# A change to a kernel

A Trainium2 kernel in raw Bass. Each change is traced through the code before it is run; then its result is given, and at the end why.

## The inputs

From the reference program:

~~~python
D_MODEL = 1024
BATCH = 1
SEQ = 512
DEPTH = 2
GRID_W = 64
CTX_LEN = 256
N_EVEN = (DEPTH + 1) // 2
N_ODD = DEPTH // 2
MLA_HEADS = 8
MLA_Q_RANK = 384
MLA_KV_RANK = 256
MLA_NOPE = 64
MLA_ROPE = 32
MLA_V = 64
MLA_QK = MLA_NOPE + MLA_ROPE
GQA_HEADS = 8
GQA_KV_HEADS = 2
GQA_DIM = 64
EVEN_SPLITS = (MLA_Q_RANK, MLA_KV_RANK, MLA_ROPE, GQA_HEADS * GQA_DIM,
               GQA_KV_HEADS * GQA_DIM, GQA_KV_HEADS * GQA_DIM)
EVEN_IN = sum(EVEN_SPLITS)
EVEN_MIX = MLA_HEADS * MLA_V + GQA_HEADS * GQA_DIM
MLSTM_HEADS = 8
MLSTM_QK = 64
MLSTM_V = 128
MLSTM_CONV = 3
MLSTM_CHUNK = 64
ODD_SPLITS = (2 * MLSTM_HEADS * MLSTM_QK, MLSTM_HEADS * MLSTM_V, MLSTM_HEADS * MLSTM_V, 4 * MLSTM_HEADS)
ODD_IN = sum(ODD_SPLITS)
D_FF = 2816
FFN_CONV = 3
Q_BLOCK = 128
ROPE_THETA = 10000.0
EPS = 1e-6
HEAD_DIM = 64
ATTN_HEADS = 8
KV_HEADS = 2
Q_PER_KV = ATTN_HEADS // KV_HEADS
ATTN_WIDTH = ATTN_HEADS * HEAD_DIM
KV_WIDTH = KV_HEADS * HEAD_DIM
WINDOW = 128
BLOCK = 128
def setup_inputs(seed=0):
    out = dict(first_inputs(seed))
    for name, value in second_inputs(seed + 1).items():
        if name != "x":
            out[name + "_2"] = value
    return out
def setup_inputs(seed=0):
    import zlib
    import numpy as np
    out = dict(_drawn_inputs(seed))
    spreads = {}
    factors = {'norm1_g': 4.199,
     'norm2_g': 2.668,
     'ffn_conv_b': 8.0,
     'mla_qa_g': 8.0,
     'mla_w_qb': 2.957,
     'mla_kva_g': 8.0,
     'mla_q_g': 8.0,
     'mla_k_g': 8.0,
     'gqa_q_g': 8.0,
     'gqa_k_g': 8.0,
     'ml_conv_b': 40.434,
     'ml_out_g': 6.998,
     'b_mod_2': 3.332,
     'g_post_2': 8.046,
     'sink_2': 24.367,
     'conv_b_2': 8.0}
    for name, (base, spread) in spreads.items():
        noise = np.random.default_rng([zlib.crc32(name.encode()), seed]).standard_normal(out[name].shape)
        drawn = base * np.exp(spread * noise) if base else spread * noise
        out[name] = __import__('jax').numpy.asarray(drawn.astype(out[name].dtype))
    for name, factor in factors.items():
        out[name] = (out[name] * factor).astype(out[name].dtype)
    return out
~~~

## The kernel

This version passes the check below. Parts that the changes do not touch are left out, as marked.

~~~python
from contextlib import ExitStack
import numpy as np
import concourse.bass as bass
from concourse import mybir
F32 = mybir.dt.float32
F32R = mybir.dt.float32r
ALU = mybir.AluOpType
AF = mybir.ActivationFunctionType
AX = mybir.AxisListType.X
P = 128
D = 1024
KD = D // P
CTX, LAT = 256, 512
# ... lines 14 to 36 left out
NO_PRODUCT = ("ada", "mod", "modsum")
# ... lines 38 to 45 left out
        self.pair = None
# ... lines 47 to 206 left out
def numbered():
    ph = plan()
    for a, p in zip(ph, ph[1:]):
        if p[0] == "norm" and a[0] == "jobs":
            last = a[1][0:KD] if p[1]["id"] == "a1" else [j for j in a[1] if j.kind not in NO_PRODUCT][-KD:]
# ... lines 212 to 236 left out
        self.at, self.known, self.sems = {}, False, {}
# ... lines 238 to 245 left out
    def wait_ge(self, sem, value):
        if value > self.seen.get(id(sem), 0):
            self.eng.wait_ge(sem, value)
            self.seen[id(sem)] = value
    def own(self):
        return self.steps.sems[self.name], self.count
    def mark(self, *key):
        self.count += 1
        self.also(*key)
        return self.steps.sems[self.name], 1
# ... lines 256 to 258 left out
def build_program(nc, dram, step):
# ... lines 260 to 264 left out
    ctx = ExitStack()
# ... lines 266 to 269 left out
    X = sb("X", [P, KD, TOK], 0)
# ... lines 271 to 277 left out
    T = [sb(f"T{i}", [P, TOK], 173 + 3 * i)[:, :] for i in range(6)]
    TR = sb("TR", [P, 4, LAT], 191)
    rope = {"G": (TR[:, 0, :], TR[:, 1, :]), "M": (TR[:, 2, :], TR[:, 3, :])}
    CONST = sb("CONST", [P, 7, P], 199)
    IDENT, ONES, BLK64, ROTG, ROTM, GE, LE = (CONST[:, i, :] for i in range(7))
# ... lines 283 to 286 left out
    STAT = sb("STAT", [P, 64], rest + 0.0625)
# ... lines 288 to 295 left out
    PAB = STAT[:, 0:16].rearrange("p (s k) -> p s k", s=2)
# ... lines 297 to 307 left out
    PTE = [sb(f"PTE{i}", [P, 6, 4, P], 104 + 12 * i) for i in range(2)]
# ... lines 309 to 335 left out
    PTW = [sb(f"PTW{i}", [P, 5, 4, P], 24 + 24 * i) for i in range(2)]
    OSG = sb("OSG", [P, 4, TOK], 158)
    SQC = sb("SQC", [P, KD, CTX], 158)
    BAND = sb("BAND", [P, 4, P], 188, F32R)
    FV = sb("FV", [P, 6, 512], 104)
    FTT = sb("FTT", [P, 2, TOK], 116)
    DFL = [sb(f"DFL{i}", [P, 4, LAT], 36 + 24 * i) for i in range(2)]
    DFC = sb("DFC", [P, 2, 2, CTX], 44)
    DFW = sb("DFW", [P, 4, P], 68)
    YB = sb("YB", [P, KD, TOK], 104)
    ring_of = dict(CQ=CQ, CKV=CKV, GQ=GQ, GK=GK, VG=VG, MQ=MQ, VM=VM, SQT=SQT, SK=SK, SV=SV, GA=GA,
                   UF=UF, SGF=SGF, CV=CV)
    pairs = [ctx.enter_context(nc.psum_tensor(f"pair{i}", [P, D], F32)) for i in range(3)]
    side = [ctx.enter_context(nc.psum_tensor(f"side{i}", [P, LAT], F32)) for i in range(2)]
    def sem(name):
        return ctx.enter_context(nc.semaphore(name))
    step.sems = {n: sem(n) for n in ("pe_done", "act_done", "dve_done", "pool_done")}
    w_loaded = [sem(f"w_loaded{i}") for i in range(NRING)]
    params_loaded = sem("params_loaded")
    consts_loaded = sem("consts_loaded")
    rope_loaded = sem("rope_loaded")
    x_loaded = [sem(f"x_loaded{k}") for k in range(KD)]
    ctx_reloaded = sem("ctx_reloaded")
    dft_loaded = sem("dft_loaded")
    stored = sem("stored")
    mod_loaded = [sem(f"mod_loaded{i}") for i in range(4)]
    block = ctx.enter_context(nc.Block())
# ... lines 363 to 380 left out
    def attn_pairs(which):
        pairs_of = []
        def pair(**kw):
            kw["b"], kw["r"] = len(pairs_of) // 2, len(pairs_of) % 2
            kw["nt"] = kw["L"] // P
            kw["wide"] = kw["L"] + (kw["sink"] is not None)
            pairs_of.append(kw)
        if which == "even":
            for hp in range(HEADS // 2):
                for qt in range(6):
                    L = CTX if qt < 2 else TOK
                    pair(q=[MQ[:, 2 * hp + s, qt * P:qt * P + P] for s in range(2)], L=L, mask=None, sink=None, split=False,
                         k=[(0, L, [MK[:, 2 * hp + s, 0:L] for s in range(2)])], out=(hp, qt),
                         v=[[VM[:, i, (2 * hp + s) * 64:(2 * hp + s) * 64 + 64] for i in range(L // P)] for s in range(2)])
            for qt in range(6):
                L = CTX if qt < 2 else TOK
                for j in range(4):
                    pair(q=[GQ[64 * s:64 * s + 64, j, qt * P:qt * P + P] for s in range(2)], L=L, mask=None, sink=None, split=True,
                         k=[(0, L, [GK[64 * s:64 * s + 64, 0, 0:L] for s in range(2)])], out=(j, qt),
                         v=[[VG[:, i, 64 * s:64 * s + 64] for i in range(L // P)] for s in range(2)])
        else:
            l = int(which[3])
            t0 = 0 if l == 0 else CTX
            for qt in range(t0 // P, 6):
# ... lines 405 to 408 left out
                ks, mask = [], None
                if own:
                    first = [1 if i < qt else 2 for i in beside]
                    mask = BAND[:, first[0]:first[-1] + 1, :]
# ... lines 413 to 416 left out
                for j in range(4):
                    c = l * HEADS + j
                    sinks = [SINKR[:, 3, c + 4 * s:c + 4 * s + 2] for s in range(2)]
                    pair(q=[SQT[64 * s:64 * s + 64, j, qt * P - t0:qt * P - t0 + P] for s in range(2)], k=ks, L=len(tiles) * P,
                         mask=mask, sink=sinks, split=True, out=(j, qt),
                         v=[[SV[:, i, 64 * s:64 * s + 64] for i in tiles] for s in range(2)])
        return pairs_of
    def attn_half(x, half):
        first = x["nt"] - x["nt"] // 2
# ... lines 426 to 431 stand in the diff
    def attn_out():
        return side[0][:, 0:2 * P]
    def ln_exp(act, dst, src, dim, key):
        n = dst.shape[0]
        act.wait_ge(*act.own())
        nc.scalar.activation(dst, src, AF.Ln, bias=EPSC[0:n, :], scale=1.0 / dim).then_inc(*act.mark(*(key + ("ln",))))
        act.wait_ge(*act.own())
        nc.scalar.activation(dst, dst, AF.Exp, scale=-0.5).then_inc(*act.mark(*(key)))
# ... lines 440 to 457 left out
    def state_psum(d, t):
        n = 4 * d + t
        bank = (pairs[2][:, 0:LAT], pairs[2][:, LAT:D], side[1][:, :])[n // 3]
        return bank[:, n % 3 * (P + 1):(n % 3 + 1) * (P + 1)]
# ... lines 462 to 467 left out
    def score_psum(h):
        return side[0][:, :] if h % 2 else pairs[1][:, LAT:D]
# ... lines 470 to 498 left out
    def mlstm_pe(pe, mm, take, free):
        for bank in (0, 1, 2, "side0", "side1"):
# ... lines 501 to 520 left out
        def falls(i, d):
            if (i, d) != (0, 0):
                pe.wait_ge(*step("fallread", i - (d == 0), 1 - d))
            spread(side[0], i, d, AROW[:, 0:LAT]).then_inc(*pe.mark("ma", i, d))
# ... lines 525 to 552 left out
        def negmax(h):
            for d in range(2):
                bank = pairs[2][:, d * LAT:d * LAT + LAT]
# ... lines 556 to 562 left out
                mm(bank, MBAND[:, 0, :], MBAND[:, 1 + d, :].unsqueeze(1).to_broadcast([P, 4, P]), start=False, stop=True).then_inc(*pe.mark("mnm", h, d))
        def scores(h):
            i, a = h // 2, 64 * (h % 2)
            if h == 0:
                pe.wait_ge(*step("kw", 3, 1))
            if h == 1:
                pe.wait_ge(*step("fallread", 3, 1))
            if h >= 2:
                pe.wait_ge(*step("weighed", h - 2, 1))
            for j in range(4):
                ins = mm(score_psum(h)[:, j * P:j * P + P], LK[a:a + 64, i, CTX + j * P:CTX + j * P + P], LQ[a:a + 64, i, j * P:j * P + P], start=True, stop=True)
            ins.then_inc(*pe.mark("ms", h))
# ... lines 575 to 589 left out
        def turn(h):
            pe.wait_ge(*step("hscaled", h))
            if h == 0:
                pe.wait_ge(*step("chain", 3))
            else:
                pe.wait_ge(*step("hmul", h - 1))
            for j in range(4):
                ins = nc.tensor.transpose(side[1][:, j * P:j * P + P], HX[:, h, j * P:j * P + P], IDENT)
            ins.then_inc(*pe.mark("mt", h))
# ... lines 599 to 610 left out
        free[0] = free[1] = [("mixed", n), ("weighed", n - 1, 1)]
        free[2] = [("decay", n, d) for d in range(2)]
# ... lines 613 to 617 left out
    def gate_rows_act(act, A):
# ... lines 619 to 621 left out
        A(W[:, 0:CTX], G[:, 0:CTX], AF.Exp, bias=STAT[:, 8:9]).then_inc(*act.mark())
        for j in range(4):
            c = CTX + j * P
            A(W[:, c:c + P], G[:, c:c + P], AF.Exp, bias=STAT[:, 4 + j:5 + j]).then_inc(*act.mark())
        act.also("wrows")
        for j in range(4):
            A(AROW[:, j * P:j * P + P], nM[:, CTX + j * P:CTX + j * P + P], AF.Exp, bias=STAT[:, 12 + j:13 + j]).then_inc(*act.mark())
        A(AROW[:, LAT:LAT + 4], STAT[:, 16:20], AF.Exp).then_inc(*act.mark("arows"))
        A(T[0][:, CTX:TOK], T[0][:, CTX:TOK], AF.Exp).then_inc(*act.mark("nerows"))
    def mlstm_act(act, A):
        def falls(i, d):
# ... lines 633 to 635 left out
            A(fall(d), side[0][:, :], AF.Copy, scale=1.0).then_inc(*act.mark("fallread", i, d))
        falls(0, 0)
        falls(0, 1)
        for i in range(4):
            for d in range(2):
                act.wait_ge(*step("mst", i, d))
                A(CST[:, i, state_from(d)[0], d, :], state_psum(d, 0), AF.Copy, scale=1.0).then_inc(*act.mark("state0", i, d))
# ... lines 643 to 646 left out
        def decays(h):
            for d in range(2):
# ... lines 649 to 652 left out
                for j in range(4):
                    A(decay_tile(h, d, j), pairs[2][:, d * LAT + j * P:d * LAT + j * P + P], AF.Exp, bias=GC[:, j, c:c + 1]).then_inc(*act.mark())
                act.also("decay", h, d)
        def rms(h):
# ... lines 657 to 661 left out
            A(m, m, AF.Ln, bias=EPSC, scale=1.0 / P).then_inc(*act.mark())
            act.wait_ge(*act.own())
            A(m, m, AF.Exp, scale=-0.5).then_inc(*act.mark("hrstd", h))
# ... lines 665 to 677 left out
    def gate_rows_dve(dve, V, part):
# ... lines 679 to 706 left out
        if part == 5:
            dve.wait_ge(*dve.own())
            V.tensor_copy(STAT[f, 0:4], nM[f, CTX - 1:CTX + 3 * P:P]).then_inc(*dve.mark())
            V.tensor_copy(STAT[b, 0:3], nM[b, CTX + P:CTX + 3 * P + 1:P]).then_inc(*dve.mark())
            V.tensor_copy(STAT[b, 3:4], nM[b, 0:1]).then_inc(*dve.mark())
            V.tensor_copy(STAT[f, 4:8], nM[f, CTX + P - 1:TOK:P]).then_inc(*dve.mark())
            V.tensor_copy(STAT[b, 4:8], nM[b, CTX:CTX + 3 * P + 1:P]).then_inc(*dve.mark())
            V.tensor_copy(STAT[f, 8:9], nM[f, CTX - 1:CTX]).then_inc(*dve.mark())
            V.tensor_copy(STAT[b, 8:9], nM[b, 0:1]).then_inc(*dve.mark())
            dve.wait_ge(*dve.own())
            TS(STAT[:, 12:16], STAT[:, 0:4], -1.0, None, ALU.mult).then_inc(*dve.mark())
            TT(STAT[:, 16:20], STAT[:, 4:8], STAT[:, 0:4], ALU.subtract).then_inc(*dve.mark("edges"))
        if part == 6:
            V.memset(MV[:, :, :, P:P + 1], 1.0).then_inc(*dve.mark("vones"))
            V.tensor_copy(MBAND[:, 0, :], IDENT).then_inc(*dve.mark())
            V.tensor_copy(MBAND[:, 1:3, :], CONST[:, 5:7, :]).then_inc(*dve.mark("mband"))
    def gate_columns_dve(dve, V, part):
# ... lines 724 to 729 left out
        else:
            dve.wait_ge(*step("gcols"))
            V.tensor_copy(GC.rearrange("p t (g x) -> p t g x", g=4), gate_rows(pairs[2][:, 0:LAT], 4)).then_inc(*dve.mark())
            V.tensor_copy(NEC.rearrange("p t (g x) -> p t g x", g=4), gate_rows(pairs[2][:, LAT:D], 4)).then_inc(*dve.mark("neread"))
    def mlstm_dve(dve, V):
        TT, STT, TS = V.tensor_tensor, V.scalar_tensor_tensor, V.tensor_scalar
        dve.wait_ge(*step("rb"))
        V.tensor_copy(RB, side[1][:, 0:32]).then_inc(*dve.mark("rbread"))
# ... lines 738 to 768 left out
        def mix(h):
            st = 32 * (h % 2)
# ... lines 771 to 777 left out
            STT(STAT[:, st:st + 8], STAT[:, st:st + 8], -1.0, STAT[:, st:st + 8], ALU.mult, ALU.max).then_inc(*dve.mark())
# ... lines 779 to 782 left out
            V.reciprocal(rec, STAT[:, st:st + 8]).then_inc(*dve.mark())
# ... lines 784 to 792 left out
        def scale(h):
            dve.wait_ge(*step("hrstd", h))
            m = STAT[:, 32 * (h % 2) + 16:32 * (h % 2) + 20]
            for j in range(4):
                hx = HX[:, h, j * P:j * P + P]
                TS(hx, hx, m[:, j:j + 1], None, ALU.mult).then_inc(*dve.mark())
            dve.also("hscaled", h)
        def gate(h):
            dve.wait_ge(*step("mt", h))
            STT(OS[:, h, :], side[1][:, :], par("out_g", h), OS[:, h, :], ALU.mult, ALU.mult).then_inc(*dve.mark("hmul", h))
# ... lines 803 to 820 left out
    def _(eng):
        pe = Engine(eng, "pe_done", step)
        free = {}
        uses = [0]
        mm = nc.tensor.matmul
# ... lines 826 to 829 left out
        def job(j, tokens=None, last=True, ks=None):
# ... lines 831 to 846 left out
            if j.kind == "ada":
                half, round = j.more["q"] // 2, j.more["q"] % 2
# ... lines 849 to 904 left out
        def sums_of(s, first, last, key):
            mm(sum_psum(s), ONES, first, start=True, stop=False)
            mm(sum_psum(s), ONES, last, start=False, stop=True).then_inc(*pe.mark(*key))
# ... lines 908 to 926 left out
        for p in phases:
            if p[0] == "cvec":
                pe.wait_ge(consts_loaded, 16)
            elif p[0] == "jobs":
# ... lines 931 to 937 left out
                for stage, j in staged(js):
# ... lines 939 to 970 left out
                    if stage == 1:
                        if j.kind == "modsum":
# ... lines 973 to 978 left out
                            free[2] = [("mod", key[0], 4 * key[1])]
                        if j.kind == "ada":
# ... lines 981 to 983 left out
                            for f in range(4):
                                ins = nc.tensor.transpose(pairs[2][:, f * P:f * P + P], AR[key[0] > 0][:, f * P:f * P + P], IDENT)
                            ins.then_inc(*pe.mark("acol", *key))
                            free[2] = [("mod",) + (key[0], 4 * key[1])]
                        if j.kind == "qk" and "norm" in j.more:
                            sums(T[j.alt], BLK64 if j.more["norm"] == "BLK64" else ONES, TOK, j.m, ("ss", j.n), ("sq", j.n))
                            free[2] = [("rstd", j.n, "ln")]
                        if j.kind == "tokmaj":
                            take(2)
                            pe.wait_ge(*step("vrow", j.n))
                            for i in range(6):
                                ins = nc.tensor.transpose(pairs[2][:, i * P:i * P + P], vrow(j)[:, i * P:i * P + P], IDENT)
                            ins.then_inc(*pe.mark("vturn", j.n))
                            free[2] = [("vdone", j.n)]
                        if j.kind == "kh":
                            sums(T[j.alt], ONES, TOK, P, ("ss", j.n), ("sq", j.n))
                            free[2] = [("rstd", j.n, "ln")]
                    if stage == 2:
                        if turned_by_pe(j):
                            take("side0")
                            pe.wait_ge(*step("scaled", j.n))
                            ins = mm(side[0][:, :], ROTG, ring_of[j.more["dst"]][:, j.more["at"], CTX - j.t0:CTX - j.t0 + LAT], start=True, stop=True)
                            ins.then_inc(*pe.mark("rot", j.n))
                            free["side0"] = [("rotread", j.n)]
            elif p[0] == "norm":
                q = p[1]
                if q["id"] == "s1":
# ... lines 1011 to 1013 left out
                    free[2] = [("nrstd", q["id"], s, "ln") for s, a, b in lat_first(q["t0"])]
# ... lines 1015 to 1020 left out
            elif p[0] == "attn":
                w = p[1]
                prs = attn_pairs(w)
                pe.wait_ge(*step("ready", w))
                pe.wait_ge(*step("ready_act", w))
                for bank in (0, 1, 2, "side0", "side1"):
                    take(bank)
                if w != "even":
                    pe.wait_ge(*step("sinks"))
                    pe.wait_ge(*step("band", w))
                def scores(p):
                    x = prs[p]
                    pieces = []
                    for c0, n, k in x["k"]:
                        for a, b in ((c0, min(512, c0 + n)), (max(512, c0), c0 + n)):
                            if a < b:
                                whole = b - a == n
                                pieces.append((a, b, k if whole else [t[:, a - c0:b - c0] for t in k]))
                    last = [None, None]
                    def piece(s, a, b, k, masked):
                        pos = (64 * s, 0) if x["split"] else (0, 0)
                        last[s] = mm(pairs[s][:, a:b], x["q"][s], k[s], start=not masked, stop=True, tile_position=pos)
                    def free_scores(s):
# ... lines 1044 to 1059 stand in the diff
                        for s in range(2):
                            free_scores(s)
                            for a, b, k in pieces:
                                piece(s, a, b, k, False)
                            last[s].then_inc(*pe.mark("s", w, p, s))
                def turn(p):
                    x = prs[p]
                    for s in range(2):
                        pe.wait_ge(*step("scaled", w, p, s))
                        for half in range(2):
                            c = 4 * p + 2 * s + half
                            if c >= 3:
                                pe.wait_ge(*step("pte", w, c - 3))
                            a, b = attn_half(x, half)
                            for i in range(a, b):
                                ins = nc.tensor.transpose(attn_turned(c)[:, (i - a) * P:(i - a) * P + P], T[2 * (p % 2) + s][:, i * P:i * P + P], IDENT)
                            ins.then_inc(*pe.mark("pt", w, c))
                def pv(b, half):
                    x = prs[2 * b]
                    out = attn_out()
                    if half == 0 and b >= 1:
                        pe.wait_ge(*step("oread", w, b - 1))
                    for c in range(8 * b + 6 + half, 8 * b - 1, -2):
                        pe.wait_ge(*step("pte", w, c))
                    for i in range(*attn_half(x, half)):
                        for s in range(2):
                            pt = (PTE if w == "even" else PTW)[b % 2][:, i, 2 * s:2 * s + 2, :]
                            ins = mm(out[64 * s:64 * s + 64, :], x["v"][s][i], pt, start=i == 0, stop=i == x["nt"] - 1, tile_position=(0, 64 * s))
                    if half:
                        ins.then_inc(*pe.mark("pv", w, b))
                n = len(prs)
                scores(0)
                for u in range(n):
                    if u + 1 < n:
                        scores(u + 1)
                    turn(u)
                    if u >= 2:
                        pv(u // 2 - 1, u % 2)
                for half in range(2):
                    pv(n // 2 - 1, half)
                free[0], free[1] = ([("exp", w, n - 1, s)] for s in range(2))
                free[2] = [("pte", w, c) for c in range(4 * n - 3, 4 * n)]
                free["side1"] = free[2]
                free["side0"] = [("oread", w, n // 2 - 1)]
                state["hready"] = [("attended",)] if w == "even" else []
            elif p[0] == "mlstm":
                mlstm_pe(pe, mm, take, free)
                state["hready"] = [("hmix",)]
            elif p[0] == "fourier":
                l = p[1]
                t0 = 0 if l == 0 else CTX
                tiles = list(range(t0 // P, 6))
                pe.wait_ge(dft_loaded, 16 * 4 * (l + 1))
                for i in tiles:
# ... lines 1114 to 1122 left out
                    free[pr] = [("fvread", l, i)]
                for f in range(2):
# ... lines 1125 to 1130 left out
                    def half(cs, at, n, tiles, table, first):
                        for x, i in enumerate(tiles):
# ... lines 1133 to 1135 left out
                    half(0, 0, LAT // 2 + 1, (2, 3, 4, 5), DFL[0], 0)
                    half(1, LAT // 2 + 1, LAT // 2 - 1, (2, 3, 4, 5), DFL[1], 1).then_inc(*pe.mark("fdft", l, f, 0))
                    if l == 0:
                        half(0, LAT, CTX // 2 + 1, (0, 1), DFC[:, 0], 0)
                        half(1, LAT + CTX // 2 + 1, CTX // 2 - 1, (0, 1), DFC[:, 1], 1).then_inc(*pe.mark("fdft", l, f, 1))
                    pe.also("fdft", l, f)
                    free[pr] = [("fdftread", l, f)]
                for f in range(2):
# ... lines 1144 to 1152 left out
                    free[pr] = [("fwread", l, f)]
# ... lines 1154 to 1165 left out
    def _(eng):
        act = Engine(eng, "act_done", step)
        A = nc.scalar.activation
        nsplit = [0]
        def split():
# ... lines 1171 to 1180 left out
        def epilogue(j, pr):
# ... lines 1182 to 1184 left out
            if j.kind == "modsum":
# ... lines 1186 to 1189 left out
                A(AR[1][:, 0:2 * P], side[1][:, 0:2 * P], AF.Copy, scale=1.0).then_inc(*act.mark("arow", *key))
            elif j.kind == "ada":
                key = m["blk"], m["group"]
                if m["q"] == 3:
# ... lines 1194 to 1197 left out
                    A(AR[0], side[1][:, :], AF.Copy, scale=1.0).then_inc(*act.mark("arow", *key))
# ... lines 1199 to 1206 left out
            elif j.kind == "krope":
# ... lines 1208 to 1211 left out
                A(KR, pairs[pr][:, 0:TOK], AF.Copy, scale=1.0).then_inc(*act.mark("psum_read", j.n))
            elif j.kind == "tokmaj":
# ... lines 1214 to 1216 left out
                A(vrow(j), pairs[pr][:, 0:TOK], AF.Copy, scale=1.0).then_inc(*act.mark("vrow", j.n))
# ... lines 1218 to 1220 left out
            elif j.kind == "qk":
# ... lines 1222 to 1229 left out
                else:
                    act.wait_ge(*act.own())
                    A(ring_of[m["dst"]][:, m["at"], 0:n], ps, AF.Copy, scale=m["scale"]).then_inc(*act.mark("psum_read", j.n))
# ... lines 1233 to 1237 left out
            elif j.kind == "gate":
# ... lines 1239 to 1243 left out
                A(T[i % 2][:, 0:n], ps, AF.Identity, scale=par("ffn_w", (j.layer * 3 + 1) * FT + i), bias=par("ffn_b", j.layer * FT + i)).then_inc(*act.mark("cmid", j.n))
# ... lines 1245 to 1251 left out
            elif j.kind == "mlqk":
# ... lines 1253 to 1257 left out
                A(T[i % 2][:, 0:n], ps, AF.Identity, scale=par("ml_w", KD + i), bias=par("ml_b", i)).then_inc(*act.mark("cmid", j.n))
# ... lines 1259 to 1267 left out
            elif j.kind == "gates":
# ... lines 1269 to 1271 left out
                if r == 0:
                    act.wait_ge(*act.own())
                    A(GR[:, 0, :], rows, AF.Identity, bias=par("gate_i")).then_inc(*act.mark("psum_read", j.n))
                else:
                    act.wait_ge(*act.own())
                    A(GR[:, 1, :], rows, AF.Identity, bias=par("gate_f")).then_inc(*act.mark("psum_read", j.n))
# ... lines 1278 to 1280 left out
                    A(T[5], T[5], AF.Exp, scale=-1.0).then_inc(*act.mark())
                    act.wait_ge(*act.own())
                    A(T[5], T[5], AF.Ln, bias=1.0).then_inc(*act.mark("softplus"))
# ... lines 1284 to 1290 left out
            elif j.kind == "yout":
# ... lines 1292 to 1298 left out
                A(YB[:, i, 0:n], ps, AF.Copy, scale=1.0).then_inc(*act.mark("psum_read", j.n))
# ... lines 1300 to 1314 left out
        def features_high(q, s, a, b, ks):
            t0 = q["t0"]
            for k in ks:
# ... lines 1318 to 1320 left out
                A(dst, t, AF.Identity, bias=modv(q["blk"], q["shift"] + k, s)).then_inc(*act.mark())
# ... lines 1322 to 1325 left out
        def turn_halves(j):
            m = j.more
            x, t = ring_of[m["dst"]][:, m["at"], CTX - j.t0:CTX - j.t0 + LAT], turned_halves(j)
            act.wait_ge(*step("scaled", j.n))
# ... lines 1330 to 1343 left out
        def low_roots():
            act.wait_ge(*step("lss", "ckv"))
            for name, k, parts in (("cq", 3, [(0, TOK, pairs[2][:, 0:TOK])]),
                                   ("ckv", 2, [(0, LAT, side[0][:, :]), (LAT, TOK, pairs[2][:, TOK:D])])):
                for a, b, ps in parts:
                    A(low_root[name][:, a:b], ps, AF.Ln, bias=EPSC, scale=1.0 / (k * P)).then_inc(*act.mark("lrstd", name, "ln"))
            for name in ("cq", "ckv"):
                act.wait_ge(*step("lrstd", name, "ln"))
                A(low_root[name], low_root[name], AF.Exp, scale=-0.5).then_inc(*act.mark("lrstd", name))
# ... lines 1353 to 1368 left out
        for pi, p in enumerate(phases):
# ... lines 1370 to 1441 left out
            elif p[0] == "attn":
                w = p[1]
                prs = attn_pairs(w)
# ... lines 1445 to 1447 left out
                    for cs in range(2):
                        act.eng.dma_start(DFL[cs][:], dram["dft_lat"][:, cs]).then_inc(dft_loaded, 16)
                    act.eng.dma_start(DFC[:], dram["dft_ctx"]).then_inc(dft_loaded, 16)
                    act.eng.dma_start(DFW[:], dram["dft_w"][l]).then_inc(dft_loaded, 16)
                def exps(p, s):
                    x = prs[p]
                    st = 12 * (p % 4)
                    act.wait_ge(*step("nmax", w, p, s))
                    if p >= 2:
                        act.wait_ge(*step("pt", w, 4 * (p - 2) + 2 * s + 1))
                    A(T[2 * (p % 2) + s][:, 0:x["wide"]], pairs[s][:, 0:x["wide"]], AF.Exp, bias=STAT[:, st + 2 + s:st + 3 + s],
                      accum_out=STAT[:, st + 6 + s:st + 7 + s]).then_inc(*act.mark("exp", w, p, s))
                def evict(p, s, half):
                    x = prs[p]
                    c = 4 * p + 2 * s + half
                    act.wait_ge(*step("pt", w, c))
                    if x["b"] >= 2:
                        act.wait_ge(*step("pv", w, x["b"] - 2))
                    a, b = attn_half(x, half)
                    A(attn_pt(w, x, s, half), attn_turned(c)[:, 0:(b - a) * P].rearrange("p (t n) -> p t n", n=P),
                      AF.Copy, scale=1.0).then_inc(*act.mark("pte", w, c))
                def out(b):
                    x = prs[2 * b]
                    j, qt = x["out"]
                    if w != "even":
                        return
                    act.wait_ge(*step("pv", w, b))
                    if x["split"]:
                        nc.scalar.copy(HH[:, 4 + j:6 + j, qt * P:qt * P + P], attn_out().rearrange("p (r t) -> p r t", t=P)).then_inc(*act.mark("ohi", w, b))
                    else:
                        A(OTF[:, j, qt * P:qt * P + 2 * P], attn_out(), AF.Copy, scale=1.0).then_inc(*act.mark("oread", w, b))
                act.wait_ge(*step("attn_free", w))
                n = len(prs)
                exps(0, 0)
                exps(0, 1)
                for u in range(n):
                    if u >= 4 and u % 2 == 0:
                        out(u // 2 - 2)
                    evict(u, 0, 0)
# ... lines 1487 to 1492 stand in the diff
                out(n // 2 - 1)
            elif p[0] == "mlstm":
                mlstm_act(act, A)
            elif p[0] == "fourier":
                l = p[1]
                t0 = 0 if l == 0 else CTX
                tiles = list(range(t0 // P, 6))
                for i in tiles:
# ... lines 1501 to 1504 left out
                    A(FV[:, i, :], pairs[pr][:, 0:512], AF.Copy, scale=1.0).then_inc(*act.mark("fvread", l, i))
                for f in range(2):
                    pr = uses[0] % 2
                    uses[0] += 1
                    for s, at, n in ((0, 0, LAT), (1, LAT, CTX))[0:2 - l]:
                        act.wait_ge(*step("fdft", l, f, s))
                        A(fsin(f, s), pairs[pr][:, at + n // 2 + 1:at + n], AF.Copy, scale=1.0).then_inc(*act.mark("fsin", l, f, s))
# ... lines 1512 to 1523 left out
            elif p[0] == "post":
                l = p[1]
                for s, a, b in lat_first(0 if l == 0 else CTX):
                    act.wait_ge(*step("pss", l, s))
                    ln_exp(act, T[3][:, a:b], sum_psum(s), D, ("prstd", l, s))
# ... lines 1529 to 1535 left out
    def _(eng):
        dve = Engine(eng, "dve_done", step)
        V = nc.vector
# ... lines 1539 to 1541 left out
        def split():
# ... lines 1543 to 1558 left out
        def sink_parts():
# ... lines 1560 to 1562 left out
            for n in range(2):
# ... lines 1564 to 1567 left out
                if n == 0:
                    TS(SINKF[:, 2, 0:2 * HEADS], SINKR[:, 0, 0:2 * HEADS].bitcast(F32), IDENT[:, 0:1], None, ALU.mult).then_inc(*dve.mark())
                dve.wait_ge(*dve.own())
            STT(SINKF[:, 3, 0:2 * HEADS], SINKR[:, 1, 0:2 * HEADS].bitcast(F32), IDENT[:, 1:2], SINKF[:, 2, 0:2 * HEADS], ALU.mult, ALU.add).then_inc(*dve.mark())
            dve.wait_ge(*dve.own())
            V.memset(SINKF[:, 3, 2 * HEADS:2 * HEADS + 2], 0.0).then_inc(*dve.mark())
            STT(SINKR[:, 3, 0:2 * HEADS], SINKF[:, 1, 0:2 * HEADS], IDENT[:, 2:3], SINKF[:, 3, 0:2 * HEADS], ALU.mult, ALU.add).then_inc(*dve.mark())
# ... lines 1575 to 1583 left out
        def epilogue(j, pr):
# ... lines 1585 to 1587 left out
            if j.kind == "krope":
                dve.wait_ge(*step("psum_read", j.n))
                dve.wait_ge(*dve.own())
                TS(KR, KR, par("mk_g"), None, ALU.mult).then_inc(*dve.mark("scaled", j.n))
# ... lines 1592 to 1661 left out
        def mod_block(j):
            blk, g, q = j.more["blk"], j.more["group"], j.more["q"]
            if j.b == 0:
                dve.wait_ge(*step("pv", "even", len(attn_pairs("even")) // 2 - 1))
# ... lines 1666 to 1706 left out
        def scale_stage(j):
            m = j.more
            if j.kind == "modsum":
# ... lines 1710 to 1713 left out
                for t in range(2):
                    got = pairs[2][:, t * P:t * P + P].rearrange("p (s h x) -> p h s x", s=2, h=2)[:, :, :, 0]
                    to = MOD[:, c:c + 8].rearrange("p (h t s) -> p h t s", h=2, t=2)[:, :, t, :]
                    TT(to, got, PAR[:, b + t:b + t + 3:2].unsqueeze(2).to_broadcast([P, 2, 2]), ALU.add).then_inc(*dve.mark())
# ... lines 1718 to 1720 left out
            if j.kind == "ada":
# ... lines 1722 to 1727 left out
                V.tensor_reduce(to, strips, AX, ALU.add).then_inc(*dve.mark())
# ... lines 1729 to 1740 left out
            if j.kind == "qk" and "norm" in m:
# ... lines 1742 to 1745 left out
                STT(ring_of[m["dst"]][0:j.m, m["at"], :], pairs[pr][0:j.m, 0:TOK], g, R[0:j.m, :], ALU.mult, ALU.mult).then_inc(*dve.mark("scaled", j.n))
# ... lines 1747 to 1754 left out
        def rope_stage(j):
# ... lines 1756 to 1775 left out
            TT(t, side[0][:, :] if turned_by_pe(j) else t, sin, ALU.mult).then_inc(*dve.mark("rotread", j.n))
# ... lines 1777 to 1779 left out
        for pi, p in enumerate(phases):
# ... lines 1781 to 1794 left out
            elif p[0] == "jobs":
                js = p[1]
                for stage, j in staged(js):
                    if stage == 0 and j.kind not in ("mod", "modsum"):
# ... lines 1799 to 1804 left out
                        if summed(j) or j.kind == "tokmaj":
                            side_jobs = [x for x in js[:i] if x.alt == j.alt and (summed(x) or x.kind == "tokmaj")]
                            last = side_jobs[-1] if side_jobs else None
# ... lines 1808 to 1810 left out
                            last = side_jobs[-1] if side_jobs else None
# ... lines 1812 to 1814 left out
                        if j.kind == "silu" and (j.more["dst"], j.more["at"]) == ("GA", 3):
                            dve.wait_ge(*step("hlo", f"s{j.layer}", 1, POOL_LO[-1]))
                            V.tensor_copy(BAND[:, 0, :], IDENT).then_inc(*dve.mark())
                            V.tensor_copy(BAND[:, 1:3, :], CONST[:, 5:7, :]).then_inc(*dve.mark())
                            V.tensor_copy(BAND[:, 3, :], ONES).then_inc(*dve.mark("band", f"win{j.layer}"))
# ... lines 1820 to 1863 left out
            elif p[0] == "norm":
# ... lines 1865 to 1868 left out
                dve.wait_ge(*step("mod", q["blk"], q["scale"] + KD - 1))
                g = PAR[:, PARAMS[q["g"]] + q["gl"] * KD:PARAMS[q["g"]] + (q["gl"] + 1) * KD]
                for s in range(2):
                    c = modcol(q["blk"]) + 2 * q["scale"] + s
                    dve.wait_ge(*dve.own())
                    STT(AB[:, s, :], MOD[:, c:c + 2 * KD - 1:2], 1.0, g, ALU.add, ALU.mult).then_inc(*dve.mark())
                for s, a, b in lat_first(t0)[0:1 if q["id"] == "s1" else 2]:
                    dve.wait_ge(*step("nrstd", q["id"], s))
                    for k in range(KD):
# ... lines 1878 to 1880 left out
                        if (q["id"], s, k) == ("a1", 0, 4):
                            split()
                    feature_low(q, s, a, b, KD - 2)
                    feature_low(q, s, a, b, KD - 1)
            elif p[0] == "attn":
                w = p[1]
                prs = attn_pairs(w)
                def negmax(p, s):
                    x = prs[p]
                    st = 12 * (p % 4)
                    nm = STAT[:, st + 2 + s:st + 3 + s]
                    dve.wait_ge(*step("s", w, p, s))
                    V.tensor_reduce(nm, pairs[s][:, 0:x["wide"]], AX, ALU.max, negate=True).then_inc(*dve.mark("nmax", w, p, s))
                def evict(p, s):
                    x = prs[p]
                    c = 4 * p + 2 * s + 1
                    dve.wait_ge(*step("pt", w, c))
                    if x["b"] >= 2:
                        dve.wait_ge(*step("pv", w, x["b"] - 2))
                    a, b = attn_half(x, 1)
                    V.tensor_copy(attn_pt(w, x, s, 1), attn_turned(c)[:, 0:(b - a) * P].rearrange("p (t n) -> p t n", n=P)).then_inc(*dve.mark("pte", w, c))
                def scale(p, s):
                    x = prs[p]
                    st = 12 * (p % 4)
                    l, t = STAT[:, st + 6 + s:st + 7 + s], T[2 * (p % 2) + s][:, 0:x["L"]]
                    dve.wait_ge(*step("exp", w, p, s))
                    V.reciprocal(STAT[:, st + 10 + s:st + 11 + s], l).then_inc(*dve.mark())
                    dve.wait_ge(*dve.own())
                    TS(t, t, STAT[:, st + 10 + s:st + 11 + s], None, ALU.mult).then_inc(*dve.mark("scaled", w, p, s))
                def out(b):
                    x = prs[2 * b]
                    j, qt = x["out"]
                    got = attn_out().rearrange("p (r t) -> p r t", t=P)
                    if w != "even":
                        t0 = 0 if w == "win0" else CTX
                        cols = slice(qt * P - t0, qt * P - t0 + P)
                        dve.wait_ge(*step("pv", w, b))
                        TT(OSG[:, j:j + 2, cols], got, GA[:, j:j + 2, cols], ALU.mult).then_inc(*dve.mark("oread", w, b))
                    elif x["split"]:
                        cols = slice(qt * P, qt * P + P)
                        dve.wait_ge(*step("ohi", w, b))
                        TT(HL[:, 4 + j:6 + j, cols], got, HH[:, 4 + j:6 + j, cols].bitcast(F32), ALU.subtract).then_inc(*dve.mark("oread", w, b))
                n = len(prs)
                negmax(0, 0)
                negmax(0, 1)
                scale(0, 0)
                scale(0, 1)
                for u in range(n):
                    if u >= 4 and u % 2 == 0:
                        out(u // 2 - 2)
# ... lines 1931 to 1937 stand in the diff
                out(n // 2 - 2)
                out(n // 2 - 1)
                if w == "even":
                    for k in range(4, KD):
                        dve.also("attended", k)
                else:
                    dve.also("gated", int(w[3]))
            elif p[0] == "mlstm":
                mlstm_dve(dve, V)
            elif p[0] == "fourier":
# ... lines 1948 to 1968 left out
            elif p[0] == "merge":
# ... lines 1970 to 1972 left out
                for i, src in enumerate((Y[:, 0, :], Y[:, 1, :], UF[:, 0, :], UF[:, 1, :])):
# ... lines 1974 to 1991 left out
    def _(eng):
        pool = Engine(eng, "pool_done", step)
        for p in phases:
# ... lines 1995 to 2001 left out
            elif p[0] == "attn":
                w = p[1]
                prs = attn_pairs(w)
                if w == "even":
                    last = max(i for i, x in enumerate(prs) if not x["split"])
                    pool.wait_ge(*step("s", w, last, 1))
                    pool.wait_ge(*step("oread", w, prs[last]["b"]))
# ... lines 2009 to 2012 left out
                else:
# ... lines 2014 to 2017 left out
                    pool.wait_ge(*step("pv", w, len(prs) // 2 - 1))
# ... lines 2019 to 2038 left out
    def _(eng):
# ... lines 2040 to 2042 left out
        for j in jobs:
            c = j.k * j.m
            src = dram["w"][offs[j]:offs[j] + P * c].rearrange("(p c) -> p c", p=P)
            if j.kind == "mod":
                if j.b == 0:
                    sp.wait_ge(*step("pv", "even", len(attn_pairs("even")) // 2 - 1))
# ... lines 2049 to 2066 left out
    step.known = True
# ... lines 2068 to 2159 left out
    both = np.concatenate([tokens(x["ctx"]), tokens(x["x"])], 2)
# ... lines 2161 to 2170 left out
    step = Steps()
# ... lines 2172 to 2176 left out
~~~

## The check

Each version is built for the chip and then run in the instruction-level simulator with its race detector on. The run must end, and the outputs must be finite and agree with the reference within bounds. A version can fail by a data race, a semaphore race, a deadlock, NaN or inf, wrong values, a read of memory that it has not written, or a refusal by the build. The simulator fills memory that was never written with NaN and refuses most reads of bytes that still belong to an earlier tile.

## Change 1, to the kernel above

~~~diff
--- before.py
+++ after.py
@@ -426,6 +426,8 @@
         return (0, first) if half == 0 else (first, x["nt"])
     def attn_turned(c):
         return (pairs[2][:, 0:LAT], pairs[2][:, LAT:D], side[1][:, :])[c % 3]
+    def evicted_by_vector(p, s, half):
+        return p % 2 == 0 and s == 0 and half == 1
     def attn_pt(w, x, s, half):
         a, b = attn_half(x, half)
         return (PTE if w == "even" else PTW)[x["b"] % 2][:, a:b, 2 * s + x["r"], :]
@@ -1044,16 +1046,17 @@
                         if p:
                             pe.wait_ge(*step("exp", w, p - 1, s))
                     if x["split"]:
-                        free_scores(0)
-                        free_scores(1)
                         for s in range(2):
+                            free_scores(s)
                             if x["mask"] is not None:
                                 mm(pairs[s][:, 0:pieces[0][1]], BAND[:, 0, :], x["mask"], start=True, stop=False)
                             if x["sink"] is not None:
                                 mm(pairs[s][:, x["L"]:x["L"] + 2], BAND[:, 3, :], x["sink"][s], start=True, stop=True)
-                        for n, (a, b, k) in enumerate(pieces):
+                            a, b, k = pieces[0]
+                            piece(s, a, b, k, x["mask"] is not None)
+                        for a, b, k in pieces[1:]:
                             for s in range(2):
-                                piece(s, a, b, k, n == 0 and x["mask"] is not None)
+                                piece(s, a, b, k, False)
                         for s in range(2):
                             last[s].then_inc(*pe.mark("s", w, p, s))
                     else:
@@ -1487,6 +1490,8 @@
                     if u + 1 < n:
                         exps(u + 1, 0)
                         exps(u + 1, 1)
+                    if not evicted_by_vector(u, 0, 1):
+                        evict(u, 0, 1)
                     evict(u, 1, 0)
                     evict(u, 1, 1)
                 out(n // 2 - 2)
@@ -1931,7 +1936,8 @@
                     if u + 1 < n:
                         negmax(u + 1, 0)
                         negmax(u + 1, 1)
-                    evict(u, 0)
+                    if evicted_by_vector(u, 0, 1):
+                        evict(u, 0)
                     if u + 1 < n:
                         scale(u + 1, 0)
                         scale(u + 1, 1)
~~~

### Trace

1. Hunks in order.
 - (a) `evicted_by_vector(p, s, half)` is new: true for even p, s == 0, half == 1.
 - (b) PE `scores`, split branch: the two `free_scores` calls, the mask and sink matmuls and the first piece become one group per s. Later pieces stay interleaved. Touched: `pairs[0]`, `pairs[1]`, waits on "exp", marks "s".
 - (c) ACT loop: adds `evict(u, 0, 1)` for odd u, after `exps(u + 1, ...)`. Touched: turned bank (4u+1)%3, PTE/PTW, mark "pte".
 - (d) DVE loop: `evict(u, 0)` now runs for even u only.

2. Hunk (b), frees. Could s=0 work touch `pairs[1]` before exp(p-1, 1) has read it? The first s=0 group writes only `pairs[0][...]`, after `free_scores(0)`. The first write to `pairs[1]` is the s=1 mask, sink or piece, all after `free_scores(1)`. `pieces[1:]` follows both frees. At the switch from non-split to split, p=24 of the even phase, the waits are exp(23, 0) and exp(23, 1). Closed by `free_scores(s)` standing first in the loop.

3. Accumulation bits. `start=True` clears the bits of the whole 2 KiB bank in the written quadrants, as the Trainium skill's PSUM page states, so order within each bank matters. Before, bank 0 of pair s saw mask, the sink if it falls there, piece 0, then later pieces. After, each pair sees exactly mask, sink, piece 0, later pieces. Only the interleaving between pair 0 and pair 1 moved, and those are different banks. If L is 640, the sink at columns 640:642 is in bank 1, and a later `start=True` there clears bits but not the sink data. Piece 0 keeps its flag: `n == 0 and x["mask"] is not None` becomes `x["mask"] is not None`. Later pieces pass False, as `n == 0` gave for n ≥ 1. Values are unchanged.

4. Even split tiles with L=768: pieces are (0,512) and (512,768). The sequence is s0, s1, s0, s1, the same as before. With L=256 there is one piece: s0, s1. Row tiles at 0 and 64 write `pairs[0]` and `pairs[1]`, so two row tiles never share a bank. The full-height mask of s=1 now follows the s=0 piece, but in another pair. Does a full-height mask or sink now come next to a 64-row piece in one bank? For s=1 the s=0 piece that used to lie between them has gone. The mask covers all rows, including rows 64 to 127 which the piece uses, so these are not two disjoint row tiles of one tiling mode. The skill also says matmuls start and complete in program order.

5. Marks "s". `last[0]` and `last[1]` are incremented after all pieces are traced. With several pieces, the last two matmuls are s0, s1. With one piece, `last[0]` is the s=0 piece, followed by the unmarked s=1 sink matmul if there is a sink, then `last[1]`. The counts still rise in issue order, no marked instruction lies between, and each mark follows every write to its own pair. `negmax(p, 0)` therefore reads a finished pair.

6. Names: `a, b, k = pieces[0]` is a local unpack and `pieces` is not empty. The old loop variable n is not used afterwards. The outer `n = len(prs)` belongs to another function scope.

7. Hunks (c) and (d), coverage. u=0: ACT evicts c=0, 2, 3 and DVE c=1. u=1: ACT evicts 4, 5, 6, 7 and DVE none. u=2: ACT 8, 10, 11 and DVE 9. Last u=47 in "even": ACT 188, 189, 190, 191. Every c is marked exactly once, and both sides use the same predicate. `pte` waits resolve by key to whichever engine marked it.

8. Consumers of "pte". `pv(b, 1)` waits for c = 8b+7, 8b+5, 8b+3, 8b+1: ACT, ACT, ACT, DVE. Could skipping by `seen` lose one? The skip is per semaphore. Having seen 8b+7 on act_done covers 8b+5 and 8b+3, which ACT marked earlier; 8b+1 is on dve_done and gets its own wait. `pv(b, 0)` waits for 8b+6, 8b+4, 8b+2, 8b, all ACT. At the end `free[2]` lists 4n-3, 4n-2, 4n-1; 4n-3 is p=n-1, odd, now ACT, and is still named by key.

9. Turned banks. Transpose c writes bank c%3 after `pe.wait_ge(*step("pte", w, c - 3))`. For c=8 the wait is on pte 5, which is the moved eviction. For c=4 it is pte 1, still DVE. No bank is rewritten before its reader ends, and ACT and DVE reading at the same time read different banks: the next tile on the bank of c=1 is c=4, and its transpose waits for pte 1.

10. Output and WAR of the moved write. `attn_pt(w, x, 0, 1)` for p=1 is slot b%2, tiles a:b, head index 0+1. The same-block p=0 write uses index 0, so they are disjoint. ACT `evict` waits for pt c and, for b ≥ 2, for pv(b-2), which read that slot. Earlier contents of that memory are released to ACT by `act.wait_ge(*step("attn_free", w))` before the loop. The operation is the same AF.Copy from PSUM to SBUF that ACT already did for the other halves; for nt=6, half 1 is 3:6, 384 columns, and for nt=2 it is 1:2.

11. Deadlock question: ACT runs exps(u+1) before evict(u, 0, 1). Take u=1. PE runs scores(2), needing exp(1, s), already issued on ACT at u=0. Then turn(1): c=4 needs pte 1 from DVE at u=0; c=5 needs pte 2; c=6 needs pte 3; c=7 needs pte 4. None needs pte 5. ACT: evict c=4, exps(2, s) needing nmax(2, s) and pt(1), pt(3), then c=5, 6, 7. DVE at u=1: negmax(2) and scale(2), waiting only on s(2) and exp(2). All progress.

12. Middle and end. At u=6 (b=3), evict waits for pv(1), issued by PE at u=5 after turn(5); its pte 13 (p=3) is issued by ACT at u=3. pv(1, 0) at u=4 needs oread 0, from `out(0)` at u=4, which needs pv(0) from u=3. At the last u, turn(47) needs up to pte 188, then pv(22, 1) and pv(23, ·) use evictions ACT reaches without waiting for either. `out(n // 2 - 1)` follows. No cycle.

13. Ordering lost on DVE: odd evictions no longer make it wait for pt(4u+1). `scale(u + 1)` writes T in place after exp(u+1), which itself waited for pt 4(u-1)+2s+1. STAT slots repeat at distance 4, and negmax(p+4) follows s(p+4), which follows exp(p+3). Final DVE `out` waits for pv, or for ohi after pv, and pv waited for every pte of its block. Later users of PTE memory released by pv stay covered. Phases whose waits are left out cannot be checked line by line.

14. Weighing: no fault appears. The riskiest new access is ACT's read of the turned bank for odd p with its write to PTE/PTW. It closes by `act.wait_ge(*step("pt", w, c))`, the pv(b-2) wait, and the PE waits on pte c-3 and 8b+5. The regrouped scores keep the order inside each bank. The forecast is a pass.

Verdict before the run: it passes the check (chance of passing: 94 in 100).

### Result

The version passed the check.

## Why change 1 passed

A near version failed with a data race:

~~~text
PsumBankConflict: PSUM bank conflict (core 0): PE WRITE(banks) and the earlier DVE READ(banks) both use PSUM bank 1, partitions 0-31, and nothing orders them: the earlier instruction is DVE instruction #208 and engine PE is only synchronized with DVE instructions through #207.
Prior Instruction I-17668 : DVE TensorReduce wait:S[pe_done]>=114 out=[dt.float32@STAT_68_set+3:[[64, 128], [1, 1]]] in=[dt.float32@banks_set+768:[[4096, 128], [1, 256]]] op=AluOpType.max axis=AxisListType.X negate=True  update:S[dve_done]++1
[cut]
~~~

From that version to this one (the hunks that bear on the fault; 3 others are left out):

~~~diff
--- before.py
+++ after.py
@@ -346,7 +346,6 @@
     ring_of = dict(CQ=CQ, CKV=CKV, GQ=GQ, GK=GK, VG=VG, MQ=MQ, VM=VM, SQT=SQT, SK=SK, SV=SV, GA=GA,
                    UF=UF, SGF=SGF, CV=CV)
-    banks = ctx.enter_context(nc.psum_tensor("banks", [P, 8 * LAT], F32))
-    pairs = [banks[:, i * D:(i + 1) * D] for i in range(3)]
-    side = [banks[:, 3 * D + i * LAT:3 * D + (i + 1) * LAT] for i in range(2)]
+    pairs = [ctx.enter_context(nc.psum_tensor(f"pair{i}", [P, D], F32)) for i in range(3)]
+    side = [ctx.enter_context(nc.psum_tensor(f"side{i}", [P, LAT], F32)) for i in range(2)]
     def sem(name):
         return ctx.enter_context(nc.semaphore(name))
@@ -427,12 +426,5 @@
         return (0, first) if half == 0 else (first, x["nt"])
     def attn_turned(c):
-        at = 3 * D + 2 * P + (c % 2) * 3 * P
-        return banks[:, at:at + 3 * P]
-    def attn_base(x, p, s):
-        masked = x["k"][0][1] if x["mask"] is not None else 2 * P
-        return (p % 2) * 3 * LAT + s * (D - masked)
-    def attn_scores(x, p, s):
-        at = attn_base(x, p, s)
-        return banks[:, at:at + x["wide"]]
+        return (pairs[2][:, 0:LAT], pairs[2][:, LAT:D], side[1][:, :])[c % 3]
     def evicted_by_vector(p, s, half):
         return p % 2 == 0 and s == 0 and half == 1
@@ -1039,41 +1031,51 @@
                     pe.wait_ge(*step("sinks"))
                     pe.wait_ge(*step("band", w))
-                def pieces(x, p, s):
-                    at, got = attn_base(x, p, s), []
+                def scores(p):
+                    x = prs[p]
+                    pieces = []
                     for c0, n, k in x["k"]:
-                        cut = -(-(at + c0 + 1) // LAT) * LAT - at
-                        for a, b in ((c0, min(cut, c0 + n)), (max(cut, c0), c0 + n)):
+                        for a, b in ((c0, min(512, c0 + n)), (max(512, c0), c0 + n)):
                             if a < b:
-                                got.append((a, s, b, k[s] if b - a == n else k[s][:, a - c0:b - c0]))
-                    return got
-                def scores(p, heads):
+                                whole = b - a == n
+                                pieces.append((a, b, k if whole else [t[:, a - c0:b - c0] for t in k]))
+                    last = [None, None]
+                    def piece(s, a, b, k, masked):
+                        pos = (64 * s, 0) if x["split"] else (0, 0)
+                        last[s] = mm(pairs[s][:, a:b], x["q"][s], k[s], start=not masked, stop=True, tile_position=pos)
+                    def free_scores(s):
+                        if p:
+                            pe.wait_ge(*step("exp", w, p - 1, s))
+                    if x["split"]:
+                        for s in range(2):
+                            free_scores(s)
+                            if x["mask"] is not None:
+                                mm(pairs[s][:, 0:pieces[0][1]], BAND[:, 0, :], x["mask"], start=True, stop=False)
+                            if x["sink"] is not None:
+                                mm(pairs[s][:, x["L"]:x["L"] + 2], BAND[:, 3, :], x["sink"][s], start=True, stop=True)
+                            a, b, k = pieces[0]
+                            piece(s, a, b, k, x["mask"] is not None)
+                        for a, b, k in pieces[1:]:
+                            for s in range(2):
+                                piece(s, a, b, k, False)
+                        for s in range(2):
+                            last[s].then_inc(*pe.mark("s", w, p, s))
+                    else:
+                        for s in range(2):
+                            free_scores(s)
+                            for a, b, k in pieces:
+                                piece(s, a, b, k, False)
+                            last[s].then_inc(*pe.mark("s", w, p, s))
+                def turn(p):
                     x = prs[p]
-                    todo = sorted((g for s in heads for g in pieces(x, p, s)), key=lambda g: g[0:2])
-                    for s in heads:
-                        if p >= 2:
-                            pe.wait_ge(*step("exp", w, p - 2, s))
-                    for s in heads:
-                        out = attn_scores(x, p, s)
-                        if x["mask"] is not None:
-                            mm(out[:, 0:x["k"][0][1]], BAND[:, 0, :], x["mask"], start=True, stop=False)
-                        if x["sink"] is not None:
-                            at = attn_base(x, p, s) + x["L"]
-                            mm(banks[:, at:at + 2], BAND[:, 3, :], x["sink"][s], start=True, stop=True)
-                    for a, s, b, k in todo:
-                        ins = mm(attn_scores(x, p, s)[:, a:b], x["q"][s], k, start=not (a == 0 and x["mask"] is not None), stop=True,
-                                 tile_position=(64 * s, 0) if x["split"] else (0, 0))
-                        if b == x["L"]:
-                            ins.then_inc(*pe.mark("s", w, p, s))
-                def turn(p, s):
-                    x = prs[p]
-                    pe.wait_ge(*step("scaled", w, p, s))
-                    for half in range(2):
-                        c = 4 * p + 2 * s + half
-                        if c >= 2:
-                            pe.wait_ge(*step("pte", w, c - 2))
-                        a, b = attn_half(x, half)
-                        for i in range(a, b):
-                            ins = nc.tensor.transpose(attn_turned(c)[:, (i - a) * P:(i - a) * P + P], T[2 * (p % 2) + s][:, i * P:i * P + P], IDENT)
-                        ins.then_inc(*pe.mark("pt", w, c))
+                    for s in range(2):
+                        pe.wait_ge(*step("scaled", w, p, s))
+                        for half in range(2):
+                            c = 4 * p + 2 * s + half
+                            if c >= 3:
+                                pe.wait_ge(*step("pte", w, c - 3))
+                            a, b = attn_half(x, half)
+                            for i in range(a, b):
+                                ins = nc.tensor.transpose(attn_turned(c)[:, (i - a) * P:(i - a) * P + P], T[2 * (p % 2) + s][:, i * P:i * P + P], IDENT)
+                            ins.then_inc(*pe.mark("pt", w, c))
                 def pv(b, half):
                     x = prs[2 * b]
@@ -1090,26 +1092,17 @@
                         ins.then_inc(*pe.mark("pv", w, b))
                 n = len(prs)
-                scores(0, (0, 1))
-                scores(1, (0, 1))
+                scores(0)
                 for u in range(n):
-                    apart = u + 2 < n and not prs[u + 2]["split"]
-                    if apart:
-                        scores(u + 2, (0,))
-                    elif u + 2 < n:
-                        scores(u + 2, (0, 1))
-                    turn(u, 0)
-                    if apart:
-                        scores(u + 2, (1,))
-                    elif u >= 2:
-                        pv(u // 2 - 1, u % 2)
-                    turn(u, 1)
-                    if apart and u >= 2:
+                    if u + 1 < n:
+                        scores(u + 1)
+                    turn(u)
+                    if u >= 2:
                         pv(u // 2 - 1, u % 2)
                 for half in range(2):
                     pv(n // 2 - 1, half)
-                for bank in range(3):
-                    free[bank] = [("exp", w, n - 1, s) for s in range(2)]
-                free["side1"] = [("pte", w, c) for c in range(4 * n - 2, 4 * n)]
-                free["side0"] = free["side1"] + [("oread", w, n // 2 - 1)]
+                free[0], free[1] = ([("exp", w, n - 1, s)] for s in range(2))
+                free[2] = [("pte", w, c) for c in range(4 * n - 3, 4 * n)]
+                free["side1"] = free[2]
+                free["side0"] = [("oread", w, n // 2 - 1)]
                 state["hready"] = [("attended",)] if w == "even" else []
             elif p[0] == "mlstm":
@@ -1903,5 +1896,5 @@
                     nm = STAT[:, st + 2 + s:st + 3 + s]
                     dve.wait_ge(*step("s", w, p, s))
-                    V.tensor_reduce(nm, attn_scores(x, p, s), AX, ALU.max, negate=True).then_inc(*dve.mark("nmax", w, p, s))
+                    V.tensor_reduce(nm, pairs[s][:, 0:x["wide"]], AX, ALU.max, negate=True).then_inc(*dve.mark("nmax", w, p, s))
                 def evict(p, s):
                     x = prs[p]
~~~

The easiest place to break was the regrouped split branch, where head 0 now writes after `free_scores(0)` alone. It holds because head 0 writes only `pairs[0]` and head 1 only `pairs[1]`. These are separate PSUM tensors of two banks each, and `free_scores(s)` stands before the first write of each head. Its wait on `exp` of pair p-1 also covers the DVE maximum of that head, since `exps` waits on `nmax`.

The near version also waited head by head for its non-split pairs, there on `exp` of pair p-2, but over shared banks. `attn_base` put head 1 of an unmasked pair at s * (D - 2 * P) = 768. The DVE read of 256 columns at `banks_set+768` lies in bank 1. `scores(u + 2, (0,))` waited only for `exp` of head 0. With L = 768, head 0 starts at 0 and covers columns 0 to 767, so it also writes bank 1. STAT+3 fits pair 0, head 1, and the writer is likely pair 2, head 0; the message does not name it. Being synchronized through #207 but not #208 fits `nmax` of head 0 against head 1.

The deciding rule, that accesses to one bank and quadrant from two engines must be ordered whatever the columns, is in the message and in the Trainium skill's PSUM page.

The moved eviction is kept by the `pt` wait and PE's wait on `pte` c - 3.

The trace in hindsight. The forecast was right. Step 2 decided it: separate pairs with `free_scores(s)` first in the loop. Steps 7 to 9 closed the moved eviction, and their counts hold: 48 even pairs, transpose 8 waiting on `pte` 5, and 8b+1 alone on DVE in full pairs of blocks. Step 3's case of L = 640 rests on left-out lines that build the windows' keys, and step 13 leaves later phases open for the same reason. The result settles both for the simulator: its race detector met no unordered access in this build, and the values agreed. Step 4's remark on full-height and 64-row matmuls in one bank stays unsettled for the chip (not run).

To carry over. When a change lets one head's matmuls start after only that head's reader wait, list the PSUM banks, not the columns, that each head covers at its widest and narrowest shapes. Per-head waits suffice only if no bank and quadrant holds both heads, or if another wait orders the other head's readers.
